# A change to a kernel

A Trainium2 kernel in raw Bass for eight cores. Each change is traced through the code before it is run; then its result is given, and at the end why.

## The inputs

From the reference program:

~~~python
D_MODEL = 1024
BATCH = 1
SEQ = 16384
DEPTH = 1
W_A = 3 * D_MODEL // 2
CONV_K = 3
CHUNK = 128
DH_B = 128
H_B = D_MODEL // DH_B
W_B = H_B * DH_B
D_FF = 4 * D_MODEL
N_PROJ = 3 * W_A + 2 * W_B + 2 * D_MODEL
LN_EPS = 1e-5
ALPHA = (2.0 * DEPTH) ** 0.25
BETA = (8.0 * DEPTH) ** -0.25
OFF_BA = 0
OFF_CA = OFF_BA + W_A
OFF_HA = OFF_CA + W_A
OFF_UB = OFF_HA + W_A
OFF_VB = OFF_UB + W_B
OFF_GA = OFF_VB + W_B
OFF_GB = OFF_GA + D_MODEL
kernel_name = "hybrid_shortconv_gmlp_deepnorm_encoder"
def setup_inputs(seed: int = 0) -> dict:
    key = jax.random.key(seed)
    ks = jax.random.split(key, 20)
    L = DEPTH
    def nrm(k, shape, scale):
        return jax.random.normal(k, shape, jnp.float32) * scale
    return {
        "x": nrm(ks[0], (BATCH, SEQ, D_MODEL), 1.0),
        "w_in": nrm(ks[1], (L, D_MODEL, N_PROJ), D_MODEL ** -0.5),
        "b_gate": nrm(ks[2], (L, 2 * D_MODEL), 0.02),
        "conv_w": nrm(ks[3], (L, CONV_K, W_A), CONV_K ** -0.5),
        "v_norm_g": 1.0 + nrm(ks[4], (L, W_B), 0.02),
        "v_norm_b": nrm(ks[5], (L, W_B), 0.02),
        "w_s": nrm(ks[6], (L, H_B, CHUNK, CHUNK), CHUNK ** -0.5),
        "b_s": 1.0 + nrm(ks[7], (L, H_B, CHUNK), 0.02),
        "w_pa": nrm(ks[8], (L, W_A, D_MODEL), W_A ** -0.5),
        "w_pb": nrm(ks[9], (L, W_B, D_MODEL), W_B ** -0.5),
        "w_o": nrm(ks[10], (L, D_MODEL, D_MODEL), BETA * D_MODEL ** -0.5),
        "ln1_g": 1.0 + nrm(ks[11], (L, D_MODEL), 0.02),
        "ln1_b": nrm(ks[12], (L, D_MODEL), 0.02),
        "w_ff1": nrm(ks[13], (L, D_MODEL, D_FF), BETA * D_MODEL ** -0.5),
        "w_ff2": nrm(ks[14], (L, D_FF, D_MODEL), BETA * D_FF ** -0.5),
        "ln2_g": 1.0 + nrm(ks[15], (L, D_MODEL), 0.02),
        "ln2_b": nrm(ks[16], (L, D_MODEL), 0.02),
    }
~~~

## The kernel

This version passes the check below. Parts that the changes do not touch are left out, as marked.

~~~python
import numpy as np
import concourse.bass as bass
import concourse.mybir as mybir
from concourse.bass_utils import run_bass_kernel_spmd
from contextlib import ExitStack
F32 = mybir.dt.float32
BF16 = mybir.dt.bfloat16
AF = mybir.ActivationFunctionType
ALU = mybir.AluOpType
NCORES = 8
D = 1024
SEQ = 16384
TOK = SEQ // NCORES
T = 1024
ST = TOK // T
# ... lines 16 to 29 left out
F2_ORDER = ("M4", "M3", "M2", "M6", "M1", "M5", "M7")
F2_PLAIN = {"M2": 0, "M5": 1}
F2_PLACE = {"M3": 0, "M4": 1, "M1": 2, "M6": 3, "M7": 4}
F2_BY_CHUNK = ("M4", "M3", "M2", "M6")
def weight_blocks():
    blocks = []
    def add(name, k0, nk, cols):
        blocks.append((name, k0, nk, cols))
# ... lines 38 to 53 left out
    for g in range(4):
        c = ((g * 256, 256),)
        p["YZ"].append((
# ... lines 57 to 63 left out
    p["F2"] = [[add("w2q" if m in F2_PLAIN else "scratch", q * 4, 4, ((0, 512),)) for q in range(4)] for m in F2_ORDER]
# ... lines 65 to 74 left out
def y_no(st, oc, name, half):
    at = ("ya", "ga", "yb", "gb").index(name)
    return st * 64 + oc * 8 + (half * 4 + at if oc == 7 else at * 2 + half)
def gate_no(st, oc, name, half):
    at = ("ga", "gb").index(name)
    return st * 32 + oc * 4 + (half * 2 + at if oc == 7 else at * 2 + half)
# ... lines 81 to 83 left out
def beats(kinds):
    return [(b, kind, b - late) for b in range(N_PAIR + 1) for kind, late in kinds if 0 <= b - late < N_PAIR]
# ... lines 86 to 90 left out
def w_no(st, kind, n):
    return st * N_W + W_SEQ.index((kind, n))
def added_no(st, kind, n):
    return st * N_3 + ADDED.index((kind, n))
def squared_no(st, kind, n):
    return st * N_3 + SQUARED.index((kind, n))
# ... lines 97 to 117 left out
    for ca in range(0 if st else 4, 12):
        for i in range(3):
            yield "third", ca, i
            if i:
                yield from side_steps(st, ca, i - 1)
        yield "conv", ca, 0
        yield from side_steps(st, ca, 2)
        for half in range(2):
            yield "b", ca, half
        yield from side_steps(st, ca, 3)
Y_ORDER = [(name, half) for name in ("ya", "ga", "yb", "gb") for half in range(2)]
Y_ORDER_END = [(name, half) for half in range(2) for name in ("ya", "ga", "yb", "gb")]
def y_steps():
    for oc in range(8):
        for name, half in (Y_ORDER_END if oc == 7 else Y_ORDER):
            yield oc, name, half
O_EARLY = ((), (("mid", 0),), (("xbf", 0), ("mid", 1)), (("xbf", 1), ("mid", 2)), (("xbf", 2), ("mid", 3)),
           (("xbf", 3),), (("mid", 4),), (("xbf", 4), ("mid", 5)))
O_LATE = {0: (("xbf", 5), ("mid", 6)), 3: (("xbf", 6), ("mid", 7)), 6: (("xbf", 7),)}
def f1_steps():
    for half in range(2):
        for fc in range(N_CONV):
            yield fc, half
F2_BANK = {"M4": 4, "M3": 0, "M2": 4, "M6": 0, "M1": 4, "M5": 0, "M7": 4}
F2_AFTER = {"M2": "M4", "M6": "M3", "M1": "M2", "M5": "M6", "M7": "M1"}
F2_SUMS = ("M2", "M6", "M1", "M5", "M7")
F2_INTO = {
    "M4": ((1, 0, 1, "first"), (0, 0, 1, "first")),
    "M3": ((0, 1, 1, "first"),),
    "M2": ((1, 0, 1, "last"), (1, 1, -1, "first")),
    "M6": ((1, 1, 1, ""),),
    "M1": ((1, 1, 1, "last"),),
    "M5": ((0, 1, 1, "last"), (0, 0, -1, "")),
    "M7": ((0, 0, 1, "last"),),
# ... lines 152 to 178 stand in the diff
O_FIRST = (2, 3, 0, 1, 4, 5, 6, 7)
O_SECOND = (2, 3, 4, 5, 6, 7, 0, 1)
O_BANKS = (3, 4, 5, 0, 3, 4, 6, 7)
O_HALO_BANKS = (2, 2, 1, 2)
SCALE_AT = {0: 1, 1: 2, 3: 3, 2: 4}
def block_uses():
    uses = {}
    for g, (lo, hi, b) in enumerate(W_PLAN["A"]):
        uses[lo] = uses[hi] = ("ch", g, 0)
        uses[b] = ("b", g, 0)
    for g, u in enumerate(W_PLAN["U"]):
        uses[u] = ("u", g, 0)
    for g, ids in enumerate(W_PLAN["YZ"]):
        for i, name in zip(ids, ("ya", "ya", "ga", "yb", "gb")):
            uses[i] = (name, g, 0)
    for g, i in enumerate(W_PLAN["F1"]):
        uses[i] = ("f1", g, 0)
    for n, ids in enumerate(W_PLAN["F2"]):
        for q, i in enumerate(ids):
            uses[i] = ("f2", n, q)
    return uses
USES = block_uses()
def build_program():
    nc = bass.Bass("TRN2", target_bir_lowering=False)
    x_d = nc.dram_tensor("x", [TOK, D], F32, kind="ExternalInput").ap()
    xh_d = nc.dram_tensor("xhT", [128, ST * 16], F32, kind="ExternalInput").ap()
    xT_d = nc.dram_tensor("xT", [ST * 1024, T], F32, kind="ExternalInput").ap()
    w0_d = nc.dram_tensor("wfirst", [2 * 1024, 512], F32, kind="ExternalInput").ap()
    wb_d = nc.dram_tensor("wblk", [NWB * 128, 2048], F32, kind="ExternalInput").ap()
    w2_d = nc.dram_tensor("w2q", [16 * 128, 2048], F32, kind="ExternalInput").ap()
    sc_d = nc.dram_tensor("scratch", [5 * 4 * 128, 2048], BF16, kind="Internal").ap()
    wg_d = nc.dram_tensor("wbig", [2 * 128, 8192], F32, kind="ExternalInput").ap()
    cv_d = nc.dram_tensor("colvecs", [128, NCV], F32, kind="ExternalInput").ap()
    wsT_d = nc.dram_tensor("wsT", [128, 1024], F32, kind="ExternalInput").ap()
# ... lines 213 to 218 left out
    with ExitStack() as es:
# ... lines 220 to 237 left out
        xhf = sb("xhf", [128, ST * 16], F32)
# ... lines 239 to 306 left out
        def landed(i):
            return 16 * sum(1 for j in range(i % NS, i + 1, NS) if j not in OPENED and BY_SP[j % NBLK] == BY_SP[i % NBLK])
        def block(st, b):
            i = st * NBLK + b
            nk, ncol = W_BLOCKS[b][2], sum(n for _, n in W_BLOCKS[b][3])
            return ring[:, i % NS, 0:nk * ncol].rearrange("p (k n) -> p k n", k=nk)
        def freed(i):
# ... lines 314 to 325 left out
            if what == "f2":
                return (pe_f2, m_no(st, F2_ORDER[g], 3) + 1) if q == 3 else (pe_fq, (st * 7 + g) * 3 + q + 1)
            return pe_y, y_no(st, 2 * g + 1, what, 1) + 1
        with nc.Block() as block_:
            @block_.tensor
            def _(e):
                def group(bank, pairs, done=None, n=512, o=0):
                    for k, (l, r) in enumerate(pairs):
# ... lines 334 to 340 left out
                def opening():
# ... lines 342 to 393 left out
                    for gi in (2, 3, 0, 1):
                        e.wait_ge(d_col, O_FIRST.index(gi) + 1)
# ... lines 396 to 399 left out
                    for gi in O_SECOND:
                        if gi >= 4:
                            e.wait_ge(d_col, O_FIRST.index(gi) + 1)
                        if gi == 7:
                            e.wait_ge(a_xh, 1)
                            e.wait_ge(d_col, 8 + O_SECOND.index(2) + 1)
# ... lines 406 to 416 left out
                    for k in range(8):
# ... lines 418 to 421 left out
                        if k < 4:
                            e.wait_ge(d_col, 8 + O_SECOND.index(bank) + 1)
                        elif k < 6:
                            e.wait_ge(d_a, O_BANKS.index(bank) + 1)
                        else:
                            e.wait_ge(d_col, 8 + O_SECOND.index(bank) + 1)
                        if k == 0:
                            e.wait_ge(a_hy, 1)
                        if k == 1:
                            e.wait_ge(d_col, 8 + O_SECOND.index(1) + 1)
# ... lines 432 to 442 left out
                def stage_a(st):
                    for kind, a, b in a_steps(st):
                        if kind == "third":
# ... lines 446 to 458 left out
                            for p in range(2):
                                if t in (0, 1):
                                    e.wait_ge(*((d_a, 4), (a_hy, 3), (a_hy, 4), (d_a, 5))[2 * t + p])
                                elif t in (24, 25):
                                    e.wait_ge(d_f2, into_done(0, "M5", bank + p))
# ... lines 464 to 471 left out
                        elif kind == "b":
# ... lines 473 to 477 left out
                            if st and ca == 0:
                                e.wait_ge(d_f2, into_done(0, "M7", 2 + half))
# ... lines 480 to 482 left out
                        elif kind == "v":
# ... lines 484 to 489 left out
                            elif tt == 0:
                                e.wait_ge(l_wide, 32 * st + 16)
                                if st:
                                    e.wait_ge(d_f2, into_done(0, "M7", 1))
# ... lines 494 to 534 left out
                def stage_y(st):
                    for oc, name, half in y_steps():
                        ids = W_PLAN["YZ"][oc // 2]
                        js = slice((oc % 2) * 128, (oc % 2 + 1) * 128)
                        hs = slice(half * 512, (half + 1) * 512)
                        bank = 2 * ("ya", "ga", "yb", "gb").index(name) + half
                        fresh = oc % 2 == 0 and half == 0
                        if name == "ya":
                            if oc == 0:
                                e.wait_ge(d_a, ab_no(st, 11, half) + 1)
                                e.wait_ge((d_m, a_gu)[half], st * 16 + 15)
                            else:
                                e.wait_ge(d_gate, gate_no(st, oc - 1, "ga", half) + 1)
# ... lines 548 to 552 left out
                        elif name == "yb":
                            if oc == 0:
                                e.wait_ge(d_bb, st * 16 + 15 + half)
                                e.wait_ge(*((d_m, st * 16 + 16), (a_gu, st * 16 + 16))[half])
                            else:
                                e.wait_ge(d_gate, gate_no(st, oc - 1, "gb", half) + 1)
# ... lines 559 to 562 left out
                        else:
                            if oc == 0 and name == "ga":
                                e.wait_ge(*((a_c, third_no(st, 11, 2) + 1), (d_ch, third_no(st, 11, 2) + 1))[half])
                            elif oc == 0:
                                e.wait_ge(d_a, ab_no(st, 11, half) + 1)
                            else:
                                e.wait_ge(a_sig, gate_no(st, oc - 1, name, half) + 1)
# ... lines 570 to 591 left out
                def half_product(st, kind, n):
# ... lines 593 to 606 left out
                        e.wait_ge(d_T, st * 4 + 4)
                        parts = [(S[:, 1, k, :], Ts[1][:, k, :]) for k in range(4)]
                    elif kind == "P7":
                        e.wait_ge(a_copy, copy_no(st, 1, n) + 1)
                        parts = [(S[:, 2, k, :], Ts[2][:, k, :]) for k in range(4)]
                    elif kind == "P4":
                        e.wait_ge(a_copy, copy_no(st, 2, n) + 1)
                        parts = [(W[:, 4 + k, 128:256], Ts[3][:, k, :]) for k in range(4)]
                    elif kind == "P5":
                        e.wait_ge(*((d_u, added_no(st, "C12", n - 2) + 1) if n >= 2 else (a_relu, f1_no(st, N_CONV - 8 + y, 1) + 1)))
                        parts = [(S[:, 0, k, :], Ts[0][:, k, :]) for k in range(4)]
                    else:
                        e.wait_ge(d_u, added_no(st, "C22", n) + 1)
                        parts = [(S[:, 3, k, :], x1T[:, 4 + k, hi]) for k in range(4)]
                    onto = kind in ("P6", "P7", "P4", "P3")
                    bank = {"P2": z, "P5": y, "P3": y}.get(kind, x)
                    for k, (l, r) in enumerate(parts):
                        i = e.matmul(ps[:, bank, :], lhsT=l, rhs=r, start=k == 0 and not onto, stop=k == 3, skip_group_check=onto)
                    i.then_inc(pe_w, 1)
                def stage_f1(st):
                    for fc, half in f1_steps():
                        n = f1_no(0, fc, half)
                        ib = W_PLAN["F1"][fc // 2]
                        W = block(st, ib)
                        if fc == 0:
                            for tt in range(half * 4, half * 4 + 4):
                                e.wait_ge(l_x1T[tt], 16 * st + 16)
                        if fc % 2 == 0 and half == 0:
                            slot_ready(st, ib)
                        if n < 8:
                            e.wait_ge(d_o, st * 8 + 4 + n // 2 + 1)
                        else:
                            e.wait_ge(a_relu, f1_no(st, 0, 0) + n - 7)
                        group(n % 8, [(W[:, kc, (fc % 2) * 128:(fc % 2 + 1) * 128], x1T[:, kc, half * 512:(half + 1) * 512]) for kc in range(8)], pe_f1)
# ... lines 641 to 647 stand in the diff
                            if m == "M1":
                                return xs1[q][:, k, ts]
                            of, half = {"M4": (16, 512), "M3": (0, 0), "M6": (0, 512), "M5": (0, 0), "M7": (16, 0)}[m]
                            return hid[:, of + 4 * q + k, half + ts.start:half + ts.stop]
                        def operands_ready(q):
                            slot_ready(st, W_PLAN["F2"][g][q])
                            if m == "M4":
                                e.wait_ge(d_hid, st * N_HID + 2 * N_CONV + (16 - N_CONV) // 2 + 2 * q + 2)
                                e.wait_ge(a_hid, squared_no(st, "C22", (16 - N_CONV) // 2 + 2 * q + 1) + 1)
                            elif m in F2_SUMS:
                                e.wait_ge(d_x, st * 20 + F2_SUMS.index(m) * 4 + q + 1)
                        def bank_ready(t):
                            if m in F2_AFTER:
                                e.wait_ge(d_f2, into_done(st, F2_AFTER[m], t))
                            else:
                                bank = F2_BANK[m] + t
                                if bank >= 6:
                                    e.wait_ge(a_relu, f1_no(st, N_CONV - 8 + bank, 1) + 1)
                                elif bank < 2:
                                    e.wait_ge(a_u, squared_no(st, "C21", N_PAIR - 2 + bank) + 1)
                                else:
                                    e.wait_ge(d_u, added_no(st, "C12" if bank < 4 else "C11", N_PAIR - 2 + bank % 2) + 1)
                        def product(q, t, k, bank, onto, c=0, n=512):
                            W = block(st, W_PLAN["F2"][g][q])
                            return e.matmul(ps[:, bank, 0:n], lhsT=left(q, k, slice(t * 128, (t + 1) * 128)), rhs=W[:, k, c:c + n],
                                            start=q == 0 and k == 0 and not onto, stop=q == 3 and k == 3, skip_group_check=onto)
                        onto = m in ("M6", "M7")
                        if m in F2_BY_CHUNK:
                            for q in range(4):
                                operands_ready(q)
                                for t in range(4):
                                    if q == 0:
                                        bank_ready(t)
                                    for k in range(4):
                                        i = product(q, t, k, F2_BANK[m] + t, onto)
                                    if q == 3:
                                        i.then_inc(pe_f2, 1)
                                if q < 3:
                                    i.then_inc(pe_fq, 1)
# ... lines 687 to 694 stand in the diff
                                pieces = ((0, 256, 0), (256, 256, 1))
                                onto = False
                                e.wait_ge(d_f2, into_done(st, "M5", 1))
                            for c, n, bank in pieces:
                                for q in range(4):
                                    if t == 0:
                                        operands_ready(q)
                                    for k in range(4):
                                        i = product(q, t, k, bank, onto, c, n)
# ... lines 704 to 709 stand in the diff
                    stage_y(st)
                    stage_o(st)
                    stage_f1(st)
                    stage_f2(st)
            @block_.scalar
            def _(e):
                def scale(ca, hc, cv):
                    e.activation(out=cv[:, 0:1024], in_=hc[:, 1:1025], func=AF.Identity, scale=colv[:, CV_CW1 + ca:CV_CW1 + ca + 1]).then_inc(a_scale, 1)
                def edge(hc):
                    e.activation(out=hc[:, 0:1], in_=hc[:, 1026:1027], func=AF.Copy).then_inc(a_edge, 1)
                def place_halo(st):
                    e.activation(out=xT[:, :, T:TH], in_=xhf[:, st * 16:(st + 1) * 16].rearrange("p (k n) -> p k n", k=8), func=AF.Copy).then_inc(a_xh, 1)
                def opening():
                    e.wait_ge(d_zero, 1)
                    e.activation(out=junk2[:], in_=regP[:, 0:8], func=AF.Copy)
                    for i in range(2):
                        e.wait_ge(l_sw[i], 16)
                        e.activation(out=ring[:, 0, i * 512:i * 512 + 256], in_=sw[:, i * 512:i * 512 + 256], func=AF.Copy).then_inc(a_cast, 1)
                    e.wait_ge(l_xh, 16)
                    place_halo(0)
                    for s in range(2):
                        for gi in (0, 2, 4, 6):
                            j, half = gi // 4, gi // 2 % 2
                            e.wait_ge((pe_o1, pe_o2)[s], gi + 1)
                            e.activation(out=hcs[2 * s + j][:, 1 + half * 512:513 + half * 512], in_=ps[:, gi, :], func=AF.Copy).then_inc(a_spill, 1)
                    e.wait_ge(l_cv, 16)
                    def halo_copy(ca):
                        e.wait_ge(pe_oh, ca + 1)
                        e.activation(out=hy[:, ca, :], in_=ps[:, O_HALO_BANKS[ca], 0:4], func=AF.Copy).then_inc(a_hy, 1)
                    def opened_edge(ca):
                        e.wait_ge(d_halo, ca + 1)
                        edge(hcs[ca])
                    e.wait_ge(p_mul, 2)
                    scale(0, hcs[0], cvs[0])
# ... lines 744 to 810 left out
                def stage_y(st):
                    for oc, name, half in y_steps():
                        if name in ("ya", "yb"):
                            continue
                        at = ("ga", "gb").index(name)
                        bank = 2 + 4 * at + half
                        e.wait_ge(pe_y, y_no(st, oc, name, half) + 1)
                        if oc == 0:
                            e.wait_ge(d_bb, st * 16 + 16)
                        else:
                            e.wait_ge(d_z, st * 16 + (oc - 1) * 2 + half + 1)
                        e.activation(out=t2[2 * at + half][:], in_=ps[:, bank, :], func=AF.Sigmoid,
                                     bias=colv[:, (CV_BGA, CV_BGB)[at] + oc:(CV_BGA, CV_BGB)[at] + oc + 1]).then_inc(a_sig, 1)
# ... lines 824 to 874 left out
                def stage_f2(st):
                    def part(tt, m):
                        e.wait_ge(d_f2, into_done(st, m, tt % 4))
                        col = 0 if tt >= 4 else 1
                        e.activation(out=st2[tt][:, 2:3], in_=st2[tt][:, col:col + 1], func=AF.Copy, scale=-1.0 / D).then_inc(a_part, 1)
                    def whole(tt, m):
# ... lines 881 to 883 left out
                        e.wait_ge(d_f2, into_done(st, m, tt % 4))
# ... lines 885 to 890 left out
                    ending = st == ST - 1
# ... lines 892 to 895 left out
                    for tt in (0, 1, 2) if ending else (0, 1, 2, 3):
                        part(tt, "M5")
                    for tt in (0, 1, 2) if ending else (0, 1, 2, 3):
                        whole(tt, "M7")
# ... lines 900 to 903 left out
                for st in range(ST):
# ... lines 905 to 908 left out
                    if st + 1 < ST:
# ... lines 910 to 912 left out
            def _(e):
# ... lines 914 to 922 left out
                def opening():
# ... lines 924 to 932 left out
                    for s in range(2):
                        for n, gi in enumerate((O_FIRST, O_SECOND)[s]):
# ... lines 935 to 967 left out
                def norm2(st, tt):
                    n = n2_no(st, tt)
                    s2 = st2[tt]
                    if n == 0:
                        e.wait_ge(l_g2, 16)
                        e.wait_ge(l_b2, 16)
                    e.wait_ge(a_sq2, n + 1)
                    e.scalar_tensor_tensor(out=rq[tt], in0=rq[tt], scalar=s2[:, 3:4], in1=g2rep, op0=ALU.add, op1=ALU.mult).then_inc(d_n1, 1)
                    e.wait_ge(a_root, n + 1)
                    e.reciprocal(out=s2[:, 21:22], in_=s2[:, 20:21]).then_inc(d_rec, 1)
                    e.wait_ge(d_rec, n + 1)
                    e.wait_ge(d_n1, n + 1)
                    e.scalar_tensor_tensor(out=rq[tt], in0=rq[tt], scalar=s2[:, 21:22], in1=b2rep, op0=ALU.mult, op1=ALU.add).then_inc(d_n2, 1)
                def form_operands(k):
                    at, earlier = pre_buffer(k)
                    b, c = raw[at], summed[at]
                    e.wait_ge(l_raw[at], 16 * earlier + 16)
                    e.tensor_tensor(out=c[:, 0, :], in0=b[:, 0, :], in1=b[:, 1, :], op=ALU.add).then_inc(d_pre, 1)
                    e.tensor_tensor(out=c[:, 1:3, :], in0=b[:, 0:2, :], in1=b[:, 2:4, :], op=ALU.add).then_inc(d_pre, 1)
                    e.wait_ge(d_pre, 4 * k + 2)
                    e.tensor_tensor(out=b[:, 2, :], in0=b[:, 2, :], in1=b[:, 1, :], op=ALU.subtract).then_inc(d_pre, 1)
                    e.tensor_tensor(out=b[:, 3, :], in0=b[:, 3, :], in1=b[:, 0, :], op=ALU.subtract).then_inc(d_pre, 1)
                def stage_a(st):
                    for kind, a, b in a_steps(st):
# ... lines 992 to 1004 left out
                        elif kind == "b":
                            a_out(st, a, b, 6 + b, t4[2 + a % 2])
                            if st == 0 and b and a in PRE_A:
                                form_operands(PRE_A[a])
                        elif kind == "tail":
                            norm2(st - 1, a)
# ... lines 1011 to 1039 left out
                def stage_y(st):
                    for oc, name, half in y_steps():
                        if name in ("ya", "yb"):
                            continue
                        at = ("ga", "gb").index(name)
                        n = gate_no(st, oc, name, half)
# ... lines 1046 to 1048 left out
                        if st == 0 and (name, half) == ("ga", 1) and oc in PRE_Y:
                            form_operands(PRE_Y[oc])
                        if name == "gb":
                            e.wait_ge(d_gate, n + 1)
                            e.tensor_tensor(out=z_sb[:, oc, half * 512:(half + 1) * 512], in0=t2[half][:], in1=t2[2 + half][:], op=ALU.add).then_inc(d_z, 1)
# ... lines 1054 to 1081 left out
                def stage_f1(st):
# ... lines 1083 to 1098 left out
                        e.wait_ge(l_slot[i % NS], landed(i))
                        W, S = block(st, ib), Ss[n % 2]
                        if n >= 2:
                            e.wait_ge(pe_w, w_no(st, "P3", n - 2) + 1)
                        a11, a12, a21, a22 = W[:, 0:4, 0:128], W[:, 4:8, 0:128], W[:, 0:4, 128:256], W[:, 4:8, 128:256]
                        done = (st * N_PAIR + n) * 4
                        e.tensor_tensor(out=S[:, 0], in0=a21, in1=a22, op=ALU.add).then_inc(d_S, 1)
                        e.tensor_tensor(out=S[:, 2], in0=a11, in1=a21, op=ALU.subtract).then_inc(d_S, 1)
                        e.wait_ge(d_S, done + 1)
                        e.tensor_tensor(out=S[:, 1], in0=S[:, 0], in1=a11, op=ALU.subtract).then_inc(d_S, 1)
                        e.wait_ge(d_S, done + 3)
                        e.tensor_tensor(out=S[:, 3], in0=a12, in1=S[:, 1], op=ALU.subtract).then_inc(d_S, 1)
                    def add(kind, n, product, i, u, bank, copied):
                        e.wait_ge(pe_w, w_no(st, product, n) + 1)
                        e.wait_ge(a_copy, copy_no(st, i, n) + 1)
                        if kind != "C12" and n:
                            e.wait_ge(a_hid, squared_no(st, kind, n - 1) + 1)
                        e.tensor_tensor(out=u[:], in0=ps[:, bank, :], in1=copied, op=ALU.add).then_inc(d_u, 1)
                    for fc, half in f1_steps():
                        n = f1_no(0, fc, half)
                        e.wait_ge(a_relu, f1_no(st, fc, half) + 1)
                        r = t2[n % 4]
                        e.tensor_tensor(out=hid[:, fc, half * 512:(half + 1) * 512], in0=r[:], in1=r[:], op=ALU.mult).then_inc(d_hid, 1)
                        ln1(st, O_LATE.get(n, ()))
                        if st == 0 and n in PRE_F:
                            form_operands(PRE_F[n])
                        if n in AFF_AT:
                            affine(AFF_AT[n])
                        for i in T_AT.get(n, ()):
                            form_T(i)
                        if n == 20:
                            form_S(0)
                    for b in range(N_PAIR + 1):
                        if b:
# ... lines 1133 to 1138 stand in the diff
                            add("C12", b - 1, "P3", 1, u12, 2 + (b - 1) % 2, copy2[(b - 1) % 2])
                            e.wait_ge(d_u, added_no(st, "C12", b - 1) + 1)
# ... lines 1141 to 1148 stand in the diff
                        e.wait_ge(pe_f2, m_no(st, m, t) + 1 + more)
                        for j, (rows, col, sign, when) in enumerate(f2_into(st, m, t)):
                            tt = 4 * rows + t
                            r = rq[tt][:, col * 512 + c:col * 512 + c + w]
                            if when == "first":
                                e.wait_ge(d_aff, st * 8 + tt + 1)
                            elif j == 0:
                                e.wait_ge(d_f2, into_done(st, m, 0) - len(f2_into(st, m, 0)))
                            bank = c // 256 if w == 256 else F2_BANK[m] + t
                            e.scalar_tensor_tensor(out=r, in0=r, scalar=ALPHA if when == "first" else 1.0, in1=ps[:, bank, 0:w], op0=ALU.mult, op1=ALU.add if sign > 0 else ALU.subtract,
                                                   accum_out=st2[tt][:, col:col + 1] if when == "last" and w == 512 else None).then_inc(d_f2, 1)
                    def lo(k):
                        return hid[:, k:k + 4, 0:512]
                    def hi(k):
                        return hid[:, k:k + 4, 512:1024]
                    def sums(m, out, a, b, op):
                        for q in range(4):
                            e.tensor_tensor(out=out(q), in0=a(4 * q), in1=b(4 * q), op=op).then_inc(d_x, 1)
                        return st * 20 + 4 * F2_SUMS.index(m) + 4
                    def stats(col, c, w, o, done):
                        e.wait_ge(d_f2, done)
                        e.bn_stats(out=st2[3][:, o:o + 6], in_=rq[3][:, col * 512 + c:col * 512 + c + w]).then_inc(d_st2, 1)
                    e.wait_ge(d_hid, st * N_HID + N_HID)
                    e.wait_ge(a_hid, st * N_3 + N_3)
                    e.wait_ge(pe_w, st * N_W + N_W)
                    done = sums("M2", lambda q: xs[q], hi, lambda k: hi(16 + k), ALU.add)
                    e.wait_ge(d_x, done)
                    done = sums("M6", lambda q: hi(4 * q), hi, lo, ALU.subtract)
                    done = sums("M1", lambda q: xs1[q], lo, lambda k: hi(16 + k), ALU.add)
                    for t in range(4):
                        into("M4", t)
                    for t in range(4):
                        into("M3", t)
                    e.wait_ge(d_x, done)
                    done = sums("M5", lambda q: lo(4 * q), lo, lambda k: lo(16 + k), ALU.add)
                    e.wait_ge(d_x, done)
                    sums("M7", lambda q: lo(16 + 4 * q), lambda k: lo(16 + k), lambda k: hi(16 + k), ALU.subtract)
                    for t in range(4):
                        into("M2", t)
                    for t in range(4):
                        into("M6", t)
                    for t in range(4):
                        into("M1", t)
                        if t:
# ... lines 1193 to 1209 stand in the diff
                    into("M7", 3, 256, 256, 1)
# ... lines 1211 to 1217 stand in the diff
                    n = n2_no(st, 3)
                    e.wait_ge(a_root, n + 1)
                    e.reciprocal(out=s2[:, 21:22], in_=s2[:, 20:21]).then_inc(d_rec, 1)
                    e.wait_ge(d_rec, n + 1)
                    for k, (c, w) in enumerate(((0, 512), (512, 256), (768, 256))):
                        e.wait_ge(d_n1, n + min(k, 1) + 1)
                        e.scalar_tensor_tensor(out=tile[:, c:c + w], in0=tile[:, c:c + w], scalar=s2[:, 21:22], in1=b2rep[:, c:c + w], op0=ALU.mult, op1=ALU.add).then_inc(d_n2, 1)
                opening()
                for st in range(ST):
                    stage_a(st)
                    stage_y(st)
                    stage_o(st)
                    stage_f1(st)
                    stage_f2(st)
            @block_.gpsimd
            def _(e):
                def load_first(s, c):
                    k0, n = W_PIECES[s][c]
                    o = (k0 % 4) * 512
                    r0 = s * 1024 + k0 * 128
                    e.dma_start(out=ring[:, 3 * s + k0 // 4, o:o + n * 512], in_=w0_d[r0:r0 + n * 128, :].rearrange("(p k) n -> p (k n)", k=n)).then_inc(l_w0[s][c], 16)
                def load_xT(st, kc):
                    r0 = st * 1024 + kc * 128
                    e.dma_start(out=xT[:, kc, 0:T], in_=xT_d[r0:r0 + 128, :]).then_inc(l_xT[kc], 16)
                def load_block(i):
                    if i >= ST * NBLK or BY_SP[i % NBLK]:
                        return
                    nk, ncol = W_BLOCKS[i % NBLK][2], sum(n for _, n in W_BLOCKS[i % NBLK][3])
                    b = i % NBLK
                    if i >= NS:
                        e.wait_ge(*freed(i - NS))
                    if W_BLOCKS[b][0] == "w2q":
                        _, g, q = USES[b]
                        source = w2_by_part[q][:, :, F2_PLAIN[F2_ORDER[g]], :]
# ... lines 1252 to 1263 left out
                def opening():
# ... lines 1265 to 1276 left out
                    for s in range(2):
                        for n, gi in enumerate(g for g in (O_FIRST, O_SECOND)[s] if g % 2):
                            j, half = gi // 4, gi // 2 % 2
                            c = hcs[2 * s + j][:, 1 + half * 512:513 + half * 512]
                            e.wait_ge(d_col, 8 * s + (O_FIRST, O_SECOND)[s].index(gi) + 1)
# ... lines 1282 to 1320 left out
                def stage_y(st):
                    o = st * NBLK + NS
                    for oc, name, half in y_steps():
                        if oc % 2 and half:
                            pa0, pa1, ga, pb, gb = W_PLAN["YZ"][oc // 2]
# ... lines 1326 to 1330 left out
                        if st == 0 and (name, half) == ("ga", 1) and oc in RAW_Y:
                            load_raw(RAW_Y[oc])
# ... lines 1333 to 1341 left out
                def stage_f1(st):
                    o = st * NBLK + NS
                    for fc, half in f1_steps():
# ... lines 1345 to 1347 left out
                        if st == 0 and f1_no(0, fc, half) in RAW_F:
                            load_raw(RAW_F[f1_no(0, fc, half)])
                    for n in range(N_PAIR):
                        load_block(o + W_PLAN["F1"][N_CONV // 2 + n])
                        if st == 0 and n in RAW_PAIR:
                            load_raw(RAW_PAIR[n])
                def stage_f2(st):
                    for b in W_PLAN["F2"][F2_ORDER.index("M2")]:
                        load_block(st * NBLK + b)
                    if st + 1 < ST:
# ... lines 1358 to 1360 left out
                    for b in W_PLAN["F2"][F2_ORDER.index("M5")]:
                        load_block(st * NBLK + b)
                    if st + 1 < ST:
# ... lines 1364 to 1366 left out
                for st in range(ST):
# ... lines 1368 to 1373 left out
            def _(e):
# ... lines 1375 to 1380 left out
                e.dma_start(out=colv[:], in_=cv_d).then_inc(l_cv, 16)
                e.wait_ge(pe_b, 8)
                e.wait_ge(d_a, 4)
                e.dma_start(out=wsf, in_=wsT_d).then_inc(l_wsf, 16)
                e.dma_start(out=bsr, in_=bs_d.broadcast_to([128, 1024])).then_inc(l_bsr, 16)
                def store_operands(k):
                    at, _ = pre_buffer(k)
                    cols = slice(k % 4 * 512, k % 4 * 512 + 512)
                    e.wait_ge(d_pre, 4 * k + 4)
                    e.dma_start(out=sc_by_part[:, 0:2, k // 4, cols], in_=raw[at][:, 2:4]).then_inc(l_sc[at], 16)
                    e.dma_start(out=sc_by_part[:, 2:5, k // 4, cols], in_=summed[at]).then_inc(l_sc[at], 16)
                for st in range(ST):
                    for kind, a, b in a_steps(st):
                        if kind == "tail":
                            e.wait_ge(d_n2, n2_no(st - 1, a) + 1)
                            store(st - 1, a).then_inc(l_y[a], 16)
                        elif kind == "b" and b and st == 0 and a in PRE_A:
                            store_operands(PRE_A[a])
                        elif kind == "su" and (a, b) == (0, 1):
                            for tt in range(8):
                                e.wait_ge(a_vn, st * 8 + tt + 1)
                                e.dma_start(out=rq[tt], in_=x_d[st * T + tt * 128:st * T + (tt + 1) * 128, :]).then_inc(l_x[tt], 16)
                    if st:
                        e.wait_ge(d_mid, st * 8)
                        e.wait_ge(a_sq2, st * 8)
                    else:
                        e.wait_ge(a_cast, 2)
                        e.wait_ge(d_cast, 2)
                    e.dma_start(out=g1[:, 0:1024], in_=g1_d.broadcast_to([128, 1024])).then_inc(l_g1, 16)
                    e.wait_ge(d_a, ab_no(st, 10, 1) + 1)
                    e.dma_start(out=b1[:, 0:1024], in_=b1_d.broadcast_to([128, 1024])).then_inc(l_b1, 16)
                    for k in PRE_Y.values() if st == 0 else ():
                        store_operands(k)
                    for tt in range(8):
# ... lines 1415 to 1421 stand in the diff
                            i = st * NBLK + W_PLAN["F2"][g][q]
                            r0 = (F2_PLACE[m] * 4 + q) * 128
                            if (st, m, q) == (0, "M4", 2):
                                store_operands(15)
                            elif (st, m, q) == (0, "M4", 3):
                                for at, sets in enumerate(PRE_SETS):
                                    e.wait_ge(l_sc[at], 32 * len(sets))
                            e.wait_ge(*freed(i - NS))
                            e.dma_start(out=ring[:, i % NS, :], in_=sc_d[r0:r0 + 128, :]).then_inc(l_fslot[i % NS], 16)
                        if (st, m) == (0, "M3"):
                            e.dma_start(out=g2rep, in_=g2_d.broadcast_to([128, 1024])).then_inc(l_g2, 16)
                            e.dma_start(out=b2rep, in_=b2_d.broadcast_to([128, 1024])).then_inc(l_b2, 16)
                    for tt in (4, 5, 6, 7) if st + 1 < ST else (4, 5, 6, 7, 0, 1, 2):
                        e.wait_ge(d_n2, n2_no(st, tt) + 1)
                        store(st, tt).then_inc(l_y[tt], 16)
                    if st + 1 == ST:
                        for k, (c, n) in enumerate(((0, 512), (512, 256), (768, 256))):
                            e.wait_ge(d_n2, n2_no(st, 3) + k + 1)
                            store(st, 3, c, n).then_inc(l_y[3 + k], 16)
                for tt in range(8):
                    e.wait_ge(l_y[tt], 48 if tt in (4, 5) else 32)
    return nc
_NC_CACHE = {}
def _pieces(m, pieces):
    n = m.shape[1]
    return np.concatenate([m[k0 * 128:(k0 + c) * 128].reshape(c, 128, n).transpose(1, 0, 2).reshape(c * 128, n) for k0, c in pieces], axis=0)
def _host_layout(x, conv_w, b_gate, v_norm_g, v_norm_b, w_s, b_s, ln1_g, ln1_b):
    xs = np.ascontiguousarray(x[0])
    cvs = np.concatenate([
        conv_w[0].reshape(3, 12, 128).transpose(2, 0, 1).reshape(128, 36),
        b_gate[0].reshape(16, 128).T,
        v_norm_g[0].reshape(8, 128).T,
        v_norm_b[0].reshape(8, 128).T,
        ln1_g[0].reshape(8, 128).T,
# ... lines 1456 to 1463 left out
    for c in range(NCORES):
# ... lines 1465 to 1467 left out
        for st in range(ST):
            g0 = c * TOK + st * T
            rows.append(_pieces(xpad[g0 + 1:g0 + T + 1].T, PIECES))
            halos.append(np.stack([xpad[g0 + T + 1], xpad[g0]], axis=1).reshape(8, 128, 2).transpose(1, 0, 2).reshape(128, 16))
        per_core.append((xc, np.concatenate(rows, axis=0), np.ascontiguousarray(np.concatenate(halos, axis=1))))
    return cvs, wsT, bsrow, per_core
def _block_layout(mats):
    wblk = np.zeros((NWB, 128, 2048), np.float32)
    for i, (name, k0, nk, cols) in enumerate(W_BLOCKS[:NWB]):
# ... lines 1477 to 1486 left out
def kernel(x, w_in, b_gate, conv_w, v_norm_g, v_norm_b, w_s, b_s, w_pa, w_pb, w_o,
# ... lines 1488 to 1495 left out
    shared = {
        "wblk": _block_layout({"w_in": w_in[0], "w_pa": w_pa[0], "w_pb": w_pb[0], "w_ff1": w_ff1[0]}),
        "w2q": _quarters(w_ff2[0]),
        "wfirst": np.concatenate([_pieces(np.concatenate([w_in[0][:, o + 256 * s:o + 256 * s + 256] for o in (OFF_CA, OFF_HA)], axis=1), p) for s, p in enumerate(W_PIECES)], axis=0),
# ... lines 1500 to 1504 left out
    for c in range(NCORES):
# ... lines 1506 to 1509 left out
        in_maps.append(m)
# ... lines 1511 to 1513 left out
~~~

## The check

Each version is built for the chip and then run in the instruction-level simulator with its race detector on. The run must end, and the outputs must be finite and agree with the reference within bounds. A version can fail by a data race, a semaphore race, a deadlock, NaN or inf, wrong values, a read of memory that it has not written, or a refusal by the build. The simulator fills memory that was never written with NaN and refuses most reads of bytes that still belong to an earlier tile. The race detector takes semaphore waits and drains, with what follows from them, as order. Queue order serves between TensorE's matmuls and transposes, except in the row-tile case below; on another engine it does not order a compute instruction's write after an earlier compute instruction's read, whatever the distance. It also counts as data races, when nothing orders them, two engines on one PSUM bank and 32-partition quadrant, reads included; two matmuls from different row tiles of one tiling mode into one bank and quadrant; and two Pool instructions in which different Q7 cores both read or both write the same 16 partitions, the cores being counted from each operand's start partition. A wait on an engine's compute instruction covers its earlier compute instructions. Most reads of SBUF or PSUM bytes last written under another tensor's name are refused, padding included.

## Change 1, to the kernel above

~~~diff
--- before.py
+++ after.py
@@ -152,27 +152,32 @@
 }
 def f2_into(st, m, t):
     return F2_INTO[m] + (((0, 0, 1, ""),) if (st, m, t) == (ST - 1, "M1", 3) else ())
+def f2_order(st):
+    order = [(m, t) for m in F2_ORDER for t in range(4)]
+    if st == ST - 1:
+        order.remove(("M5", 3))
+        order.insert(-1, ("M5", 3))
+    return order
 def into_done(st, m, t):
     n = sum(4 * len(v) for v in F2_INTO.values()) * st
-    for other in F2_ORDER[:F2_ORDER.index(m)]:
-        n += sum(len(f2_into(st, other, u)) for u in range(4))
-    return n + sum(len(f2_into(st, m, u)) for u in range(t + 1))
+    order = f2_order(st)
+    return n + sum(len(f2_into(st, *step)) for step in order[:order.index((m, t)) + 1])
 def m_no(st, m, t):
-    return st * 28 + F2_ORDER.index(m) * 4 + t
+    return st * 28 + f2_order(st).index((m, t))
 PRE_A = {5: 0, 7: 1, 9: 2, 11: 3}
-PRE_Y = {oc: 4 + oc for oc in range(8)}
-PRE_F = {2: 12, 9: 13}
-PRE_BEAT = {2: 14, 7: 15}
+PRE_Y = {oc: 4 + oc for oc in range(7)}
+PRE_F = {2: 11, 8: 12, 21: 13}
+PRE_BEAT = {3: 14, 6: 15}
 RAW_A = {7: 2, 9: 3, 11: 4}
 RAW_Y = {oc: 5 + oc for oc in range(8)}
-RAW_F = {0: 13, 20: 14}
-RAW_PAIR = {3: 15}
+RAW_F = {15: 13}
+RAW_PAIR = {0: 14, 3: 15}
 PRE_SETS = ((0, 2, 4, 7, 10), (1, 3, 5, 8, 11, 13, 14, 15), (6, 9, 12))
 def pre_buffer(k):
     at = [k in sets for sets in PRE_SETS].index(True)
     return at, PRE_SETS[at].index(k)
 AFF_AT = {8: 0, 9: 1, 10: 2, 11: 3}
-AFF_BEAT = {1: 4, 3: 5, 4: 6, 5: 7}
+AFF_BEAT = {1: 4, 2: 5, 4: 6, 5: 7}
 T_AT = {14: (0, 1), 17: (2, 3)}
 def n2_no(st, tt):
     return st * 8 + (tt - 4 if tt >= 4 else tt + 4)
@@ -641,7 +646,7 @@
                     for kind, n in W_SEQ[:-2]:
                         half_product(st, kind, n)
                 def stage_f2(st):
-                    for g, m in enumerate(F2_ORDER):
+                    def make(g, m, tiles=range(4)):
                         def left(q, k, ts):
                             if m == "M2":
                                 return xs[q][:, k, ts]
@@ -687,8 +692,8 @@
                                 if (m, q) == ("M4", 0):
                                     for kind, n in W_SEQ[-2:]:
                                         half_product(st, kind, n)
-                            continue
-                        for t in range(4):
+                            return
+                        for t in tiles:
                             bank_ready(t)
                             pieces = ((0, 512, F2_BANK[m] + t),)
                             if (st, m, t) == (ST - 1, "M7", 3):
@@ -704,6 +709,16 @@
                                     if t == 3 and q < 3 and c + n == 512:
                                         i.then_inc(pe_fq, 1)
                                 i.then_inc(pe_f2, 1)
+                    if st + 1 < ST:
+                        for g, m in enumerate(F2_ORDER):
+                            make(g, m)
+                    else:
+                        for g, m in enumerate(F2_ORDER[:5]):
+                            make(g, m)
+                        make(5, "M5", range(3))
+                        make(6, "M7", range(3))
+                        make(5, "M5", (3,))
+                        make(6, "M7", (3,))
                 opening()
                 for st in range(ST):
                     stage_a(st)
@@ -1133,6 +1148,8 @@
                             add("C22", b - 1, "P5", 2, u22, 2 + (b - 1) % 2, copy3)
                         if b < N_PAIR:
                             add("C11", b, "P2", 0, u11, 4 + b % 2, copy1)
+                        if st == 0 and b in PRE_BEAT:
+                            form_operands(PRE_BEAT[b])
                         if b in AFF_BEAT:
                             affine(AFF_BEAT[b])
                         if b:
@@ -1141,8 +1158,6 @@
                             e.scalar_tensor_tensor(out=hid[:, N_CONV + 2 * (b - 1), 512:1024], in0=u12[:], scalar=0.0, in1=u12[:], op0=ALU.max, op1=ALU.mult).then_inc(d_hid, 1)
                         if b + 1 < N_PAIR:
                             form_S(b + 1)
-                        if st == 0 and b in PRE_BEAT:
-                            form_operands(PRE_BEAT[b])
                 def stage_f2(st):
                     ending = st == ST - 1
                     def into(m, t, c=0, w=512, more=0):
@@ -1193,17 +1208,20 @@
                             norm2(st, 3 + t)
                     into("M5", 0)
                     norm2(st, 7)
-                    for t in range(1, 4):
+                    for t in range(1, 3):
                         into("M5", t)
                     if not ending:
+                        into("M5", 3)
                         for t in range(4):
                             into("M7", t)
                         return
-                    stats(1, 0, 512, 6, into_done(st, "M5", 3))
                     for t in range(3):
                         into("M7", t)
                         if t:
                             norm2(st, t - 1)
+                    into("M5", 3)
+                    stats(1, 0, 512, 6, into_done(st, "M5", 3))
+                    norm2(st, 2)
                     s2, tile = st2[3], rq[3]
                     into("M7", 3, 0, 256)
                     stats(0, 0, 256, 0, into_done(st, "M7", 3))
@@ -1211,7 +1229,6 @@
                     stats(0, 256, 256, 12, into_done(st, "M7", 3) + 1)
                     e.wait_ge(d_st2, 3)
                     e.bn_aggr(out=s2[:, 18:20], in_=s2[:, 0:18]).then_inc(d_agg, 1)
-                    norm2(st, 2)
                     e.wait_ge(d_agg, 1)
                     for c in (0, 512):
                         e.scalar_tensor_tensor(out=tile[:, c:c + 512], in0=tile[:, c:c + 512], scalar=s2[:, 18:19], in1=g2rep[:, c:c + 512], op0=ALU.subtract, op1=ALU.mult).then_inc(d_n1, 1)
@@ -1415,7 +1432,7 @@
                         e.wait_ge(d_xbf, st * 8 + tt + 1)
                         e.dma_start(out=x1T[:, :, tt * 128:(tt + 1) * 128], in_=xbt[tt % 3], transpose=True).then_inc(l_x1T[tt], 16)
                     if st == 0:
-                        for k in (12, 13, 14):
+                        for k in (11, 12, 13, 14):
                             store_operands(k)
                     for g, m in enumerate(F2_ORDER):
                         for q in range(4) if m in F2_PLACE else ():
~~~

### Trace

1. Hunks in order.
 - `f2_order`, `into_done`, `m_no`: numbering of `d_f2` and `pe_f2`. In the last supertile M5 tile 3 goes just before M7 tile 3.
 - `PRE_Y`, `PRE_F`, `PRE_BEAT`, `RAW_F`, `RAW_PAIR`, `AFF_BEAT`: places of `form_operands`, `load_raw`, `affine` (buffers `raw`, `summed`, `rq`; semaphores `d_pre`, `l_raw`, `l_sc`, `d_aff`).
 - PE `stage_f2`: the body becomes `make(g, m, tiles)`; the last supertile runs M5 0-2, M7 0-2, M5 3, M7 3.
 - DVE `stage_f1`: `form_operands(PRE_BEAT[b])` moves to after C11.
 - DVE `stage_f2`: `into("M5", 3)`, its `stats` and `norm2(st, 2)` move.
 - SP: the store list becomes 11 to 14.

2. Numbering. `order.remove(("M5", 3))` leaves 27 entries and `insert(-1, ...)` places it before the last one. Positions are M5 0,1,2 = 20,21,22; M7 0,1,2 = 23,24,25; M5 3 = 26; M7 3 = 27. PE issues `make(5,"M5",range(3))`, `make(6,"M7",range(3))`, `make(5,"M5",(3,))`, `make(6,"M7",(3,))`: the same sequence, and M7 3's second piece makes count 29, matching `more=1`. DVE runs M5 0,1,2, M7 0,1,2, M5 3, M7 3, so `d_f2` agrees too. For st 0 the old formulas result. TensorE matmuls complete in program order, so each `pe_f2` value names one tile.

3. Does M7 tile 3 read `rq[3]` before M5 tile 3 has written it? M5's second entry `(0, 0, -1, "")` writes `rq[3]` columns 0 to 511. `into("M7", 3, 0, 256)` waits only for `into_done(st, m, 0) - len(...)`, which now ends at M5 tile 2. DVE queue order does not serve for a read after a write. But between them stands `stats(1, 0, 512, 6, into_done(st, "M5", 3))`, whose `e.wait_ge(d_f2, done)` covers both increments of M5 3. The stats also read column half 1 after its "last" write. That wait closes it.

4. M5 tile 3 itself: its first entry waits for everything through M1 3, which includes M4, M3, M6 and the extra `(0, 0, 1, "")`. M7 tiles 0-2 wait through M5 2, enough for `rq[0]` to `rq[2]`. No stale read there.

5. PSUM. M5 3 writes bank 3 after `bank_ready(3)` (M6 3 drained). M7 0-2 accumulate in banks 4-6 onto M1, after `into_done(M1, t)`. M7 3 uses banks 0 and 1 with `onto = False` after `into_done(st, "M5", 1)`, so M5 0 and 1 are drained. M5 3 starts with `start` true in bank 3, where no other group is open; `first_mm` clears that bank only, as the Trainium skill's PSUM page states. Clean.

6. `operands_ready` runs only at `t == 0`. `make(5,"M5",(3,))` skips it, but PE passed those waits in the earlier call. `pe_fq` increments need `t == 3`, which still come M5 first, M7 second, in the order `(st * 7 + g) * 3 + q + 1` expects.

7. Can slots deadlock? M7 0 needs all four M7 blocks in the ring, loaded after `freed(i - NS)`. M5's blocks are now freed only at M5 3, after M7 0. If `NS` were under 8, an M7 block would need an M5 slot and the ring would lock; at 8 the M7 blocks need M1's slots, free before M5. `NS` is in a left-out line. Printed lines bound it: `load_block(o + W_PLAN["F1"][...])` reaches `NS` blocks past the last F1 block, while M2 (offset 9 onward if the F2 blocks follow F1 directly) is loaded separately in `stage_f2`, so it is at most 8. The two scratch groups M4 and M3 filling exactly that reach suggest 8. This stays the open risk.

8. `norm2(st, 2)` before M7 3: `n` = 8·1+6. It waits `a_sq2` and `a_root` to 15, from ScalarE after `whole(2, "M7")`, which waits `d_f2` through M7 2, already emitted. ScalarE waits no later count there in the printed lines; lines 885 to 890 are left out. `d_rec` and `d_n1` still go tile 2, then tile 3. `part` for tiles 0 to 2 waits M5 0-2 only. The final `e.wait_ge(d_agg, 1)` now follows `bn_aggr` directly, so `s2[:, 18:19]` is ordered.

9. Operand forming. DVE order: PRE_A 0-3, PRE_Y 4-10, F1 steps 2, 8, 21 give 11, 12, 13, beats 3 and 6 give 14, 15. It is ascending, so `e.wait_ge(d_pre, 4 * k + 2)` holds. Step 21 exists: `n == 20` was already used and two halves per chunk make an even count.

10. SP order: 4-10 from `PRE_Y.values()`, the transposes, 11 to 14, then 15 at M4 q 2; every k once, so `32 * len(sets)` holds for 5, 8 and 3. Transposes need `d_xbf`, finished at F1 step 6 (`O_LATE`). Form 11 at step 2 needs raw 11 (gpsimd, Y step 6) after store 8: no SP transpose is involved.

11. Raw 13 at gpsimd step 15: its set's predecessor is 11. Store 11 needs `d_pre` 48 (step 2) and the transposes, so it can finish before DVE blocks at step 21. The PE progress for gpsimd's step 15 depends on ReLUs well below 21. Raw 14 at `RAW_PAIR` 0 follows 13's store, and needs pair 0's block freed. DVE blocks on it at beat 3, after C12 of pairs 0 and 1 has waited on P3. Raw 15 at pair 3 needs store 14; DVE blocks at beat 6, after C12 of pair 3 at beat 4. That form now precedes C12 of pair 5, which pair 3 does not need. M4 q 2 gets 15 from beat 6, earlier than before. No cycle appears. `load_raw`'s own wait is in a left-out line.

12. Overwrite of `summed[1]`: form 13 waits `l_raw` for its own load, which for a correct `load_raw` follows store 11. Form 12 moves from step 2 to 8, so buffer set 2 lives longer; whether it shares bytes with T or S buffers is left out, and form_T begins at step 14.

13. `affine(5)` at beat 2 keeps the order 4,5,6,7, so `d_aff` numbering stands. The moved form sits between C11 and C12 and shares no printed tensor with `u11` or `u12`.

14. Weighing. The renumbering agrees on PE, DVE and ScalarE. The riskiest new access is M7 3's read of `rq[3]` columns 0 to 511, closed by the wait inside `stats(1, 0, 512, 6, into_done(st, "M5", 3))`. Remaining doubt is the ring depth and the hidden sharing of buffer set 2. The forecast is a pass.

Verdict before the run: it passes the check (chance of passing: 77 in 100).

### Result

The version passed the check.

## Why change 1 passed

A near version deadlocked:

~~~text
DeadlockException: Deadlock detected!
simulate(): machine quiescent with 5 timeline(s) still parked — deadlock:
  Core 0: PL waits for SP, SP waits for DVE, DVE waits for PL.
  Core 0: PL is stuck at I-10347 (EventSemaphore, just before kernel.py:1280): l_sc1 (Sem154) is 128 and must be >= 160. SP I-10674 (DMACopy, kernel.py:1407) would add 16, but comes 1 instruction after I-10673, where SP is stuck; 5 more instructions would add to it.
[cut]
~~~

From that version to this one:

~~~diff
--- before.py
+++ after.py
@@ -647,6 +647,5 @@
                         half_product(st, kind, n)
                 def stage_f2(st):
-                    late = []
-                    def make(g, m):
+                    def make(g, m, tiles=range(4)):
                         def left(q, k, ts):
                             if m == "M2":
@@ -695,5 +694,5 @@
                                         half_product(st, kind, n)
                             return
-                        def tile(t, onto):
+                        for t in tiles:
                             bank_ready(t)
                             pieces = ((0, 512, F2_BANK[m] + t),)
@@ -711,13 +710,14 @@
                                         i.then_inc(pe_fq, 1)
                                 i.then_inc(pe_f2, 1)
-                        for t in range(4):
-                            if (st, m, t) == (ST - 1, "M7", 3):
-                                late[0](3, False)
-                            if (st, m, t) == (ST - 1, "M5", 3):
-                                late.append(tile)
-                            else:
-                                tile(t, onto)
-                    for g, m in enumerate(F2_ORDER):
-                        make(g, m)
+                    if st + 1 < ST:
+                        for g, m in enumerate(F2_ORDER):
+                            make(g, m)
+                    else:
+                        for g, m in enumerate(F2_ORDER[:5]):
+                            make(g, m)
+                        make(5, "M5", range(3))
+                        make(6, "M7", range(3))
+                        make(5, "M5", (3,))
+                        make(6, "M7", (3,))
                 opening()
                 for st in range(ST):
@@ -1433,5 +1433,5 @@
                         e.dma_start(out=x1T[:, :, tt * 128:(tt + 1) * 128], in_=xbt[tt % 3], transpose=True).then_inc(l_x1T[tt], 16)
                     if st == 0:
-                        for k in (12, 13, 14):
+                        for k in (11, 12, 13, 14):
                             store_operands(k)
                     for g, m in enumerate(F2_ORDER):
~~~

The place most easily broken is the handshake for operand set 11. With `PRE_Y` cut to `range(7)`, SP's `for k in PRE_Y.values()` stores only 4 to 10, and set 11 is now formed at F1 step 2. The added `11` in `for k in (11, 12, 13, 14)` is what stores it.

`PRE_SETS` puts 1, 3, 5, 8, 11, 13, 14, 15 on buffer 1, and each store adds 2 × 16 to `l_sc[1]`. Reloading it for 13 therefore needs five stores, 160.

The near version stored `(12, 13, 14)`. `l_sc1` stopped at 128, the stores of 1, 3, 5, 8. PL held raw 13 for 160; DVE waited for PL, by the code at forming 13; SP waited for DVE, one instruction before I-10674, which fits `e.wait_ge(d_pre, 4 * k + 4)` for k = 13. That DMA and five more are the two each of 13, 14, 15, too late to help.

The rule comes from the code: a count can be met only if every increment it needs is issued by an instruction that does not itself depend on that wait. The other differing lines, PE's `late` closure against `tiles`, issue the same tile order and act differently only in the last supertile's code path, while raw 13 is loaded under `st == 0`, so they play no part in this hang.

On a chip. No chip run of this version is shown, and a pass in the simulator leaves that open.

The trace in hindsight. Steps 10 and 11 decided it: 0 to 3 from `PRE_A`, 4 to 10, then 11 to 14, then 15 store every set once, and 13's reload follows store 11, whose `d_pre` 48 comes at step 2. Step 14 ranks `rq[3]` as the riskiest access, while the near version's run broke for want of store 11. Step 7's ring depth of 8 is a guess from left-out lines; step 11's PE progress, its block wait for raw 14 (`load_block` returns at once for a block in `BY_SP`) and `load_raw` wait, step 12's sharing of buffer set 2, and step 8's ScalarE order rest on left-out lines too. The pass settles in the simulator that none of these hangs or races; the message's 160 confirms the `load_raw` count for 13.

To carry over. When a change moves a work item from one schedule table to another, check that every engine that loops over those tables, the storing queue included, still handles each item once, and recount the semaphore totals that later buffer reloads wait for.
